# A change to a kernel

A Trainium2 kernel in Tile. Each change is traced through the code before it is run; then its result is given, and at the end why.

## The inputs

From the reference program:

~~~python
D_MODEL = 1024
BATCH = 1
SEQ = 256
DEPTH = 2
N_HEADS = 16
HEAD_DIM = 64
ATTN_DIM = N_HEADS * HEAD_DIM
ROT_DIM = HEAD_DIM // 4
ROPE_THETA = 500000.0
D_FF = 2816
FFN_RESIDUAL_WEIGHT = 0.5
N_A_LAYERS = DEPTH // 2
N_B_LAYERS = DEPTH - N_A_LAYERS
DILATION_PAIRS = ((128, 1), (512, 4), (2048, 16))
MOBA_BLOCK = 256
MOBA_TOPK = 3
MOBA_Q_CHUNK = 32
RMS_EPS = 1e-6
kernel_name = 'hybrid_dilated_moba_yoco'
_drawn_inputs = setup_inputs
def setup_inputs(seed: int = 0) -> dict:
    key = jax.random.key(seed)
    ks = jax.random.split(key, 18)
    f32 = jnp.float32
    def w(k, shape, fan_in):
        return jax.random.normal(k, shape, f32) * (fan_in ** -0.5)
    def gain(k, shape):
        return 1.0 + 0.02 * jax.random.normal(k, shape, f32)
    return {
        'x': jax.random.normal(ks[0], (BATCH, SEQ, D_MODEL), f32),
        'ffn1_norm': gain(ks[1], (DEPTH, D_MODEL)),
        'ffn1_w_gate': w(ks[2], (DEPTH, D_MODEL, D_FF), D_MODEL),
        'ffn1_w_up': w(ks[3], (DEPTH, D_MODEL, D_FF), D_MODEL),
        'ffn1_w_down': w(ks[4], (DEPTH, D_FF, D_MODEL), D_FF),
        'mix_norm': gain(ks[5], (DEPTH, D_MODEL)),
        'ffn2_norm': gain(ks[6], (DEPTH, D_MODEL)),
        'ffn2_w_gate': w(ks[7], (DEPTH, D_MODEL, D_FF), D_MODEL),
        'ffn2_w_up': w(ks[8], (DEPTH, D_MODEL, D_FF), D_MODEL),
        'ffn2_w_down': w(ks[9], (DEPTH, D_FF, D_MODEL), D_FF),
        'a_w_qkv': w(ks[10], (N_A_LAYERS, D_MODEL, 3 * ATTN_DIM), D_MODEL),
        'a_w_o': w(ks[11], (N_A_LAYERS, ATTN_DIM, D_MODEL), ATTN_DIM),
        'kv_norm': gain(ks[12], (D_MODEL,)),
        'kv_w': w(ks[13], (D_MODEL, 2 * ATTN_DIM), D_MODEL),
        'b_w_q': w(ks[14], (N_B_LAYERS, D_MODEL, ATTN_DIM), D_MODEL),
        'b_w_o': w(ks[15], (N_B_LAYERS, ATTN_DIM, D_MODEL), ATTN_DIM),
        'final_norm': gain(ks[16], (D_MODEL,)),
    }
def setup_inputs(seed=0):
    import zlib
    import numpy as np
    out = dict(_drawn_inputs(seed))
    spreads = {}
    factors = {'ffn1_norm': 4.464,
     'mix_norm': 6.527,
     'ffn2_norm': 5.076,
     'kv_norm': 8.0,
     'final_norm': 2.859}
    for name, (base, spread) in spreads.items():
        noise = np.random.default_rng([zlib.crc32(name.encode()), seed]).standard_normal(out[name].shape)
        drawn = base * np.exp(spread * noise) if base else spread * noise
        out[name] = __import__('jax').numpy.asarray(drawn.astype(out[name].dtype))
    for name, factor in factors.items():
        out[name] = (out[name] * factor).astype(out[name].dtype)
    return out
~~~

## The kernel

This version passes the check below.

~~~python
from contextlib import ExitStack
import numpy as np
import concourse.bass as bass
import concourse.tile as tile
from concourse import mybir
from concourse.masks import make_identity
from concourse._compat import with_exitstack
F32 = mybir.dt.float32
F32R = mybir.dt.float32r
AF = mybir.ActivationFunctionType
ALU = mybir.AluOpType
P = 128
S = 256
NT = S // P
D = 1024
KD = D // P
F = 2816
KF = F // P
H = 16
DH = 64
HG = 4
NG = H // HG
ROT = 16
HALF = ROT // 2
LEAD = 4
SEVEN = {"f11": {1: 1, 3: 3, 5: 5, 7: 7}}
for f in ("f10", "f20", "f21"):
    SEVEN[f] = {0: 1, 1: 2, 3: 4, 5: 6, 7: 10}
EPS = 1e-6
SCALE = DH ** -0.5
BIG = 1e30
GAINS = [("ffn1_norm", 0), ("mix_norm", 0), ("ffn2_norm", 0), ("kv_norm", None),
         ("ffn1_norm", 1), ("mix_norm", 1), ("ffn2_norm", 1)]
def shape_constants():
    inv = np.float32(500000.0) ** (-np.arange(HALF, dtype=np.float32) / np.float32(HALF))
    ang = np.arange(S, dtype=np.float32)[:, None] * inv.astype(np.float32)[None, :]
    cos, sin = np.cos(ang).astype(np.float32), np.sin(ang).astype(np.float32)
    rot = np.zeros((NT, P, 2, ROT), np.float32)
    for t in range(NT):
        c, s = cos[t * P:(t + 1) * P], sin[t * P:(t + 1) * P]
        rot[t, :, 0] = np.concatenate([c, c], axis=1)
        rot[t, :, 1] = np.concatenate([-s, s], axis=1)
    diff = np.arange(S)[:, None] - np.arange(S)[None, :]
    causal = diff >= 0
    count = np.zeros((S, S), np.float32)
    for window, dil in ((128, 1), (512, 4), (2048, 16)):
        count += causal & (diff <= window) & (diff % dil == 0)
    masks = np.zeros((2, P, 3 * P), np.float32)
    for i, c in enumerate((count, causal.astype(np.float32))):
        with np.errstate(divide="ignore"):
            m = np.where(c > 0, np.log(np.maximum(c, 1)) / SCALE, -BIG).astype(np.float32)
        masks[i, :, :P] = m[:P, :P]
        masks[i, :, P:] = m[P:]
    return rot, masks
@with_exitstack
def trunk(ctx: ExitStack, tc: tile.TileContext, a: dict, out: bass.AP):
    nc = tc.nc
    PS = bass.MemoryType.PSUM
    const = ctx.enter_context(tc.tile_pool(name="const", bufs=1))
    rawp = ctx.enter_context(tc.tile_pool(name="rawp", bufs=4))
    wp = ctx.enter_context(tc.tile_pool(name="wp", bufs=8))
    xp = ctx.enter_context(tc.tile_pool(name="xp", bufs=1))
    ap_ = ctx.enter_context(tc.tile_pool(name="ap", bufs=22))
    ep = ctx.enter_context(tc.tile_pool(name="ep", bufs=5))
    pp = ctx.enter_context(tc.tile_pool(name="pp", bufs=2))
    sp = ctx.enter_context(tc.tile_pool(name="sp", bufs=4))
    accp = ctx.enter_context(tc.tile_pool(name="accp", bufs=5, space=PS))
    trp = ctx.enter_context(tc.tile_pool(name="trp", bufs=3, space=PS))
    def atile(shape, dt=F32, name="a"):
        return ap_.tile(shape, dt, tag="a", name=name)
    def acc(name):
        return accp.tile([P, 512], F32, tag="acc", name=name)
    def flat(ap):
        return ap.rearrange("p c n -> p (c n)")
    def parts_of(hi, lo, src, scale=1.0, later=None):
        def rest():
            if isinstance(scale, float):
                return nc.vector.tensor_sub(lo, src, hi.bitcast(F32))
            return nc.vector.scalar_tensor_tensor(lo, src, scale, hi.bitcast(F32), op0=ALU.mult, op1=ALU.subtract)
        first = nc.scalar.activation(hi, src, AF.Copy, scale=scale)
        (later or (lambda call: call()))(rest)
        return first
    def etile(name, dt=F32):
        return ep.tile([P, S], dt, tag="e", name=name)
    def trt(name):
        return trp.tile([P, 512], F32, tag="tr", name=name)
    h = const.tile([P, NT, D], F32, name="h")
    gT = const.tile([P, len(GAINS) * KD], F32, name="gT")
    nc.scalar.dma_start(gT, a["gains"])
    BF16 = mybir.dt.bfloat16
    fill = const.tile([P, 512], BF16, name="fill")
    nc.vector.memset(fill, 1.0)
    busy = trt("busy")
    for i in range(8):
        nc.tensor.matmul(busy, fill[:, :P], fill, start=True, stop=True)
    ones = const.tile([P, P], F32, name="ones")
    nc.vector.memset(ones, 1.0)
    expo = const.tile([P, 1], F32, name="expo")
    nc.vector.memset(expo, -0.5)
    def table(func, after):
        scrap = sp.tile([P, 1], F32, tag="scrap", name="scrap")
        nc.scalar.activation(scrap, after, func, scale=0.0)
    table(AF.Silu, expo)
    ident = const.tile([P, P], F32, name="ident")
    make_identity(nc, ident)
    rot = const.tile([P, NT, 2, ROT], F32, name="rot")
    masks = const.tile([P, 2, 3 * P], F32, name="masks")
    def late_constants():
        nc.sync.dma_start(rot, a["rot"].rearrange("t p c n -> p t c n"))
        nc.sync.dma_start(masks, a["masks"].rearrange("i p n -> p i n"))
    def unit(name, k, n, srcs):
        raw = rawp.tile([P, k, n], F32, tag="raw", name=f"raw_{name}")
        for dst, src in srcs:
            nc.sync.dma_start(raw if dst is None else raw[:, :, dst], src)
        return pieces_of(name, raw, k, n)
    def pieces_of(name, raw, k, n):
        pieces = []
        for j in range(0, k, 1024 // n):
            kk = min(1024 // n, k - j)
            wh = wp.tile([P, kk, n], F32R, tag="wh", name=f"wh_{name}_{j}")
            wl = wp.tile([P, kk, n], F32R, tag="wl", name=f"wl_{name}_{j}")
            r = raw[:, j:j + kk, :]
            nc.scalar.activation(wh, r, AF.Copy)
            nc.vector.tensor_sub(wl, r, wh.bitcast(F32))
            for i in range(kk):
                pieces.append((wh[:, i, :], wl[:, i, :]))
        return pieces
    def rows(w, k0, k, c0, n):
        return w[k0 * P:(k0 + k) * P, c0:c0 + n].rearrange("(k p) n -> p k n", p=P)
    def product(accs, xh, xl, ws, first, last):
        for ac, (wh, wl) in zip(accs, ws):
            nc.tensor.matmul(ac, xh, wh, start=first(ac) if callable(first) else first, stop=False)
        for ac, (wh, wl) in zip(accs, ws):
            nc.tensor.matmul(ac, xh, wl, start=False, stop=False)
        for ac, (wh, wl) in zip(accs, ws):
            nc.tensor.matmul(ac, xl, wh, start=False, stop=last)
    def products_t(acs, wss, xs, first, last):
        for ac, ws in zip(acs, wss):
            for i, ((wh, wl), x) in enumerate(zip(ws, xs)):
                nc.tensor.matmul(ac, wh, flat(x), start=first and i == 0, stop=False)
        for ac, ws in zip(acs, wss):
            for i, ((wh, wl), x) in enumerate(zip(ws, xs)):
                nc.tensor.matmul(ac[:, :S], wl, x[:, 0, :], start=False, stop=last and i == len(ws) - 1)
    pairs = {}
    def gain(k, gi, name, src, tag="x"):
        if k % 2 == 0:
            pairs[tag] = xp.tile([P, 2, 2, S], F32R, tag=f"{tag}{k // 2}", name=f"x_{name}_{k}")
        x = pairs[tag][:, k % 2]
        g = gT[:, gi * KD + k:gi * KD + k + 1]
        parts_of(x[:, 0, :], x[:, 1, :], src, g)
        return x
    class Rows:
        def __init__(self, xs):
            self.xs = xs
        def __getitem__(self, t):
            return [tuple(x[:, i, t * P:(t + 1) * P] for i in range(2)) for x in self.xs]
    class Norm:
        def __init__(self, gi, name, also=None):
            self.gi, self.name, self.also = gi, name, also
            self.x, self.x2, self.col, self.row, self.late = [], [], None, None, []
        def scale(self, k, src):
            self.x.append(gain(k, self.gi, self.name, src))
        def finish(self):
            v = sp.tile([P, NT], F32, tag="var", name=f"v_{self.name}")
            nc.vector.scalar_tensor_tensor(v, self.sums[:, :, 0], EPS, self.sums[:, :, 1], op0=ALU.add, op1=ALU.add)
            r = sp.tile([P, NT], F32, tag="rms", name=f"c_{self.name}")
            nc.gpsimd.tensor_tensor(r, v, expo.to_broadcast([P, NT]), op=ALU.pow)
            half = sp.tile([P, NT], F32, tag="half", name=f"half_{self.name}")
            nc.vector.tensor_scalar_mul(half, r, 0.5)
            self.col = [r[:, t:t + 1] for t in range(NT)]
            self.half = [half[:, t:t + 1] for t in range(NT)]
        def spread(self, bank=trt):
            ps = bank(f"row_{self.name}")[:, :S]
            for t in range(NT):
                diag = ep.tile([P, P], F32, tag="e", name=f"diag_{self.name}_{t}")
                nc.vector.tensor_scalar_mul(diag, ident, self.col[t])
                nc.tensor.matmul(ps[:, t * P:(t + 1) * P], ones, diag, start=True, stop=True)
            self.row = sp.tile([P, S], F32, tag="row", name=f"r_{self.name}", bufs=1)
            nc.vector.tensor_copy(self.row, ps)
        def part(self, t, c):
            if not c and not t:
                self.sums = sp.tile([P, NT, 2], F32, tag="sums", name=f"sums_{self.name}")
            junk = atile([P, 512], name=f"sq_{self.name}_{t}{c}")
            nc.scalar.activation(junk, h[:, t, c * 512:(c + 1) * 512], AF.Square, scale=D ** -0.5,
                                 accum_out=self.sums[:, t, c:c + 1])
        def turn(self, c):
            trs = []
            for j in range(2):
                tr = trt(f"x_{self.name}_{c}{j}")
                for i in range(2):
                    k = 4 * c + 2 * j + i
                    for t in range(NT):
                        nc.tensor.transpose(tr[:, (2 * i + t) * P:(2 * i + t + 1) * P], h[:, t, k * P:(k + 1) * P], ident)
                    src = tr[:, i * S:(i + 1) * S]
                    self.scale(k, src)
                    if self.also is not None:
                        self.x2.append(gain(k, self.also, f"{self.name}2", src, "kx"))
        def last(self):
            if self.late is not None:
                self.turn(1)
                self.late = None
                self.finish()
        def done(self, t, c):
            self.part(t, c)
            if (t, c) == (0, 1):
                self.turn(0)
    class Agenda:
        def __init__(self):
            self.now, self.calls = 0.0, []
            self.hot, self.behind = (), {}
        def mark(self, ins):
            self.behind[ins.ins.engine] = ins.ins.name
            return ins
        def queue(self, ins):
            name = self.behind.get(ins.ins.engine)
            if name is not None:
                tc.add_manual_dep(ins.ins, name, mybir.DependencyInfo(mybir.DependencyClass.NoSync, mybir.DependencyReason.DATA))
        def clear(self, ahead=1.4):
            for at, call, _ in self.calls:
                if call in self.hot and at <= self.now + ahead:
                    return at - self.now + 0.01
            return 0.0
        def after(self, wait, call, *args):
            self.calls.append((self.now + wait, call, args))
            self.calls.sort(key=lambda c: c[0])
        def soon(self, call):
            self.after(0.7, call)
        def freed(self, rest):
            self.after(0.7, lambda: self.mark(rest()))
        def run_next(self):
            at, call, args = self.calls.pop(0)
            self.now = max(self.now, at)
            call(*args)
        def run(self, steps):
            for cost in steps:
                if cost is None:
                    self.run_next()
                    continue
                self.now += cost
                while self.calls and self.calls[0][0] <= self.now:
                    self.run_next()
    class Pieces:
        def __init__(self, specs, agenda):
            self.specs, self.raws, self.parts, self.rest = specs, [], [], []
            self.agenda, self.asked = agenda, 0
        def load(self, u):
            while len(self.raws) <= min(u, len(self.specs) - 1):
                name, k, n, srcs = self.specs[len(self.raws)]
                raw = rawp.tile([P, k, n], F32, tag="raw", name=f"raw_{name}")
                for dst, src in srcs:
                    nc.sync.dma_start(raw if dst is None else raw[:, :, dst], src)
                self.raws.append(raw)
        def split(self, i):
            end = 2 * len(self.specs)
            while self.asked <= min(i, end - 1):
                m = self.asked
                self.load(m // 2 + 2)
                self.asked += 1
                self.agenda.after(self.agenda.clear(), self.emit, m)
        def emit(self, i):
            end = 2 * len(self.specs)
            while len(self.parts) <= i:
                m = len(self.parts)
                u, j = divmod(m, 2)
                self.load(u + 2)
                name, k, n, _ = self.specs[u]
                k //= 2
                raw = self.raws[u][:, j * k:j * k + k]
                wh, wl = [wp.tile([P, k, n], F32R, tag=tag, name=f"{tag}_{name}_{j}") for tag in ("wh", "wl")]
                self.agenda.queue(nc.scalar.activation(wh, raw, AF.Copy))
                self.parts.append([(wh[:, r, :], wl[:, r, :]) for r in range(k)])
                self.rest.append(lambda wl=wl, raw=raw, wh=wh: self.agenda.queue(nc.vector.tensor_sub(wl, raw, wh.bitcast(F32))))
                while len(self.rest) > (m < end - 1):
                    self.rest.pop(0)()
        def __getitem__(self, i):
            self.split(i + LEAD)
            end = 2 * len(self.specs)
            self.emit(min(i + 1, end - 1))
            return self.parts[i]
    TURNED = [(0, 0, 0, 512), (1, 0, 0, 512), (0, 1, 0, 512), (1, 1, 0, 512)]
    STRAIGHT = [(0, 0, 0, 512), (0, 1, 0, 512), (1, 0, 0, 512), (1, 1, 0, 512)]
    def split(name, src, n):
        wh, wl = [wp.tile([P, n], F32R, tag=tag, name=f"{tag}_{name}") for tag in ("wh", "wl")]
        nc.scalar.activation(wh, src, AF.Copy)
        def rest():
            nc.vector.tensor_sub(wl, src, wh.bitcast(F32))
        return [(wh[:, i:i + 512], wl[:, i:i + 512]) for i in range(0, n, 512)], rest
    def weight_sums(name, j, raw, tag):
        both = [xp.tile([P, 2, 512], F32, tag=f"{tag}{2 * (j % 2) + i}", name=f"t_{name}_{i}") for i in range(2)]
        (t1, t3), (t2, t4) = [(b[:, 0], b[:, 1]) for b in both]
        nc.vector.tensor_sub(both[0], raw[:, :, 512:], raw[:, 0, :].rearrange("p (c n) -> p c n", n=512))
        nc.vector.tensor_sub(t2, raw[:, 1, 512:], t1)
        nc.vector.tensor_sub(t4, raw[:, 1, :512], t2)
        return both
    def pair_of_rows(name, w, u):
        raw = rawp.tile([P, 2, D], F32, tag="raw", name=f"raw_{name}_{u}")
        nc.sync.dma_start(raw, rows(w, 2 * u, 2, 0, D))
        return raw
    def sevenths(name, raw, both):
        (b11,), one = split(f"{name}_a", raw[:, 0, :512], 512)
        one()
        (b21, b22), two = split(f"{name}_b", raw[:, 1, :], 1024)
        two()
        (w1, w3), three = split(f"{name}_c", flat(both[0]), 1024)
        three()
        (w2, w4), four = split(f"{name}_d", flat(both[1]), 1024)
        four()
        return b11, b21, b22, w1, w3, w2, w4
    def down(name, w, blocks, sums, scale, segs, done, tail=4, halved=False, ready=(), inside={}):
        seven = SEVEN[name[:3]]
        order = [u for u in range(KF // 2) if u not in seven.values()]
        order = [seven[i] if i in seven else order.pop(0) for i in range(KF // 2)]
        accs = {(t, c): acc(f"dn_{name}_{t}_{c}") for t, c, _, _ in segs}
        p1, p5, p7 = [trt(f"dn_{name}_p{i}") for i in (1, 5, 7)]
        p6 = acc(f"dn_{name}_p6")
        held, begun = [], []
        def begins(ac):
            new = all(ac is not b for b in begun)
            begun.append(ac)
            return new
        def lhs(k, t):
            return [blocks[k][:, i, t * P:(t + 1) * P] for i in range(2)]
        def cols(ws, c, o=0, n=512):
            return tuple(w[:, c * 512 + o:c * 512 + o + n] for w in ws)
        def close(t, c, ac, o=0):
            hc = h[:, t, c * 512 + o:c * 512 + o + ac.shape[1]]
            nc.vector.scalar_tensor_tensor(hc, ac, scale[t], hc, op0=ALU.mult, op1=ALU.add)
        def gather():
            close(0, 0, p1)
            u, v = [atile([P, 512], name=f"u_{name}_{i}") for i in range(2)]
            nc.scalar.activation(u, p1, AF.Copy)
            nc.vector.tensor_add(u, p6, u)
            close(0, 1, u)
            close(0, 1, p5)
            nc.vector.tensor_add(v, p7, u)
            close(1, 0, v)
            close(1, 1, v)
            close(1, 1, p5)
        for i, u in enumerate(order):
            if i in inside:
                inside[i]()
            if i in seven:
                j = list(seven).index(i)
                raw = pair_of_rows(name, w, u)
                both = ready[j] if j < len(ready) else weight_sums(f"{name}_{u}", j, raw, "x" if name[:3] == "f11" else "kx")
                b11, b21, b22, w1, w3, w2, w4 = sevenths(f"{name}_{u}", raw, both)
                a11, a12, a22 = lhs(2 * u, 0), lhs(2 * u + 1, 0), lhs(2 * u + 1, 1)
                s1, s2, s3, s4 = [[sums[j][:, i, n] for i in range(2)] for n in range(4)]
                last = j == len(seven) - 1
                for ac, x, b, mine in ((p1, a11, b11, True), (accs[0, 0], a12, b21, False), (accs[0, 1], s4, b22, False),
                                       (p5, s1, w1, True), (p7, s3, w3, True), (p6, s2, w2, True), (accs[1, 0], a22, w4, False)):
                    product([ac], *x, [b], begins, last and mine)
                if last:
                    gather()
                continue
            for n, ws in enumerate(unit(f"{name}_{u}", 2, D, [(None, rows(w, 2 * u, 2, 0, D))])):
                k = 2 * i + n
                if k < KF - tail:
                    for t in range(NT):
                        ends = halved and t == 1 and k == 2 * max(set(range((KF - tail) // 2)) - set(seven)) + 1
                        for cs in ([0], [1]) if ends else ([0, 1],):
                            product([accs[t, c] for c in cs], *lhs(2 * u + n, t), [cols(ws, c) for c in cs], begins, ends and cs == [1])
                else:
                    held.append((2 * u + n, ws, k == KF - tail, k == KF - 1))
        if halved:
            close(1, 1, accs[1, 1])
        for t, c, _, _ in segs:
            split_ = halved and (t, c) == (1, 1)
            for o, n in ((0, 256), (256, 256)) if split_ else ((0, 512),):
                ac = trt(f"dn_{name}_{t}_{c}_{o}")[:, :n] if split_ else accs[t, c]
                for k, ws, head, end in held:
                    product([ac], *lhs(k, t), [cols(ws, c, o, n)], split_ and head, end)
                close(t, c, ac, o)
                done(t, c, o, n)
    def joined(ac, name):
        s = etile(f"j_{name}")
        nc.scalar.activation(s, ac[:, S:], AF.Copy)
        nc.vector.tensor_add(s, ac[:, :S], s)
        return s
    def ffn_blocks(name, wg, wu, wd, norm, opening=False):
        blocks, ready = [], []
        seven = SEVEN[name]
        pairs = list(seven.values())
        def both(f, pair):
            acs = [acc(f"{name}_{n}{f}") for n in "gu"]
            cols = slice(f % 2 * P, (f % 2 + 1) * P)
            products_t(acs, [[(wh[:, cols], wl[:, cols]) for wh, wl in w] for w in pair], norm.x, True, True)
            return acs
        def join(f, gate, up):
            return f, joined(gate, f"{name}_g{f}"), joined(up, f"{name}_u{f}")
        def close(f, g, u):
            nc.vector.tensor_mul(g, g, norm.row)
            nc.scalar.activation(g, g, AF.Silu)
            nc.vector.tensor_mul(g, g, u)
            x = atile([P, 2, S], F32R, name=f"act_{name}_{f}")
            parts_of(x[:, 0], x[:, 1], g)
            blocks.append(x)
            gs.append(g)
            if f % 2 and f // 2 in pairs[:4]:
                add_up(f // 2, *gs[-2:])
        def add_up(u, g0, g1):
            s = pp.tile([P, 4, P], F32, tag="pT", name=f"s_{name}_{u}")
            a11, a21, a12, a22 = [g[:, t * P:(t + 1) * P] for g in (g0, g1) for t in range(NT)]
            nc.vector.tensor_add(s[:, 0], a21, a22)
            nc.vector.tensor_sub(s[:, 1], s[:, 0], a11)
            nc.vector.tensor_sub(s[:, 2], a11, a21)
            nc.vector.tensor_sub(s[:, 3], a12, s[:, 1])
            if len(sums) < 4:
                x = ap_.tile([P, 2, 4, P], F32R, tag=f"qk{'hl'[len(sums) % 2]}", name=f"sums_{name}_{u}", bufs=2)
            else:
                x = xp.tile([P, 2, 4, P], F32R, tag="x0", name=f"sums_{name}_{u}")
            parts_of(x[:, 0], x[:, 1], s)
            sums.append(x)
        done, gs, sums = [], [], []
        def close_all():
            if done and norm.row is None:
                norm.spread()
            for args in done:
                close(*join(*args))
            done.clear()
        def open_four():
            fs = range(4)
            acs = [[(trt if i > 2 or (i == 2 and n == "u") else acc)(f"{name}_{n}{i}") for n in "gu"] for i in fs]
            xT = [xp.tile([P, 2, S], F32, tag=f"kx{i}", name=f"xT_{i}") for i in range(4)]
            raws = [[rawp.tile([P, 4, 512], F32, tag="raw", name=f"raw_{n}{i}") for n in "gu"] for i in range(2)]
            steps = [(0, 1), (1, 1), (2, 2), (4, 2), (6, 2)]
            for k, kk in steps:
                for queue, dst, src in ((nc.sync, xT[k // 2][:, k % 2:k % 2 + kk], a["xT"][:, k:k + kk, :]),
                                        (nc.sync, raws[k // 4][0][:, k % 4:k % 4 + kk], rows(wg, k, kk, 0, 512)),
                                        (nc.sync, raws[k // 4][1][:, k % 4:k % 4 + kk],
                                         rows(wu, k, kk, 0, 512))):
                    queue.dma_start(dst, src)
            nc.sync.dma_start(h, a["x"].rearrange("(t p) d -> p t d", p=P))
            ws = {}
            def wide(k, i, b):
                nc.tensor.matmul(acs[i][b], ws[k][b][0][:, i * P:(i + 1) * P], flat(norm.x[k]), start=k == 0, stop=False)
            def narrow(k, i, b):
                nc.tensor.matmul(acs[i][b][:, :S], ws[k][b][1][:, i * P:(i + 1) * P], norm.x[k][:, 0, :],
                                 start=False, stop=k == KD - 1)
            for k, kk in steps:
                ks = range(k, k + kk)
                for i in ks:
                    norm.scale(i, xT[i // 2][:, i % 2, :])
                if k % 2 == 0:
                    tiles = [[wp.tile([P, 2, 512], F32R, tag=tag, name=f"{tag}_{n}0_{k}") for tag in ("wh", "wl")] for n in "gu"]
                for (wh, wl), raw in zip(tiles, raws[k // 4]):
                    part, raw = slice(k % 2, k % 2 + kk), raw[:, k % 4:k % 4 + kk]
                    nc.scalar.activation(wh[:, part], raw, AF.Copy)
                    nc.vector.tensor_sub(wl[:, part], raw, wh[:, part].bitcast(F32))
                for i in ks:
                    ws[i] = [(wh[:, i % 2], wl[:, i % 2]) for wh, wl in tiles]
                if k + kk < KD:
                    for i in ks:
                        for call in (wide, narrow):
                            for b in range(2):
                                for f in fs:
                                    call(i, f, b)
            for c in range(2):
                for t in range(NT):
                    norm.part(t, c)
            norm.late = None
            norm.finish()
            held = None
            for f in fs:
                for call in (wide, narrow):
                    for i in ks:
                        for b in range(2):
                            call(i, f, b)
                if f == 1:
                    norm.spread(acc)
                    close(*held)
                held = join(f, *acs[f])
                if f:
                    close(*held)
        if opening:
            open_four()
        for f in range(4 if opening else 0, KF, 2):
            ws = zip(*[unit(f"{name}_{n}{f}", KD, S, [(None, rows(w, 0, KD, f * P, S))])
                       for n, w in (("g", wg), ("u", wu))])
            if f == 0:
                acs = [[(trt if i and n == "u" else acc)(f"{name}_{n}{i}") for n in "gu"] for i in range(2)]
                for k, pair in enumerate(ws):
                    if k == 1:
                        norm.last()
                    for i in range(2):
                        for ac, (wh, wl) in zip(acs[i], pair):
                            cols = slice(i * P, (i + 1) * P)
                            products_t([ac], [[(wh[:, cols], wl[:, cols])]], norm.x[k:k + 1], k == 0, k == KD - 1)
                if norm.col is None:
                    norm.finish()
                done += [(i, *acs[i]) for i in range(2)]
                continue
            pair = list(zip(*ws))
            if f in (14, 18) and len(pairs) > 4:
                j = len(ready)
                ready.append(weight_sums(f"{name}_s{j}", j, pair_of_rows(f"{name}_s", wd, pairs[j]), "kx"))
            for i in (f, f + 1):
                acs = both(i, pair)
                close_all()
                done.append((i, *acs))
        close_all()
        inside = {3: lambda: add_up(pairs[4], *gs[2 * pairs[4]:2 * pairs[4] + 2])} if len(pairs) > 4 else {}
        return blocks, sums, ready, inside
    def ffn(name, layer, which, norm, after, opening=False):
        wg, wu, wd = (a[f"ffn{which}_w_{n}"][layer] for n in ("gate", "up", "down"))
        blocks, sums, ready, inside = ffn_blocks(name, wg, wu, wd, norm, opening)
        if which == 1:
            table(AF.Exp, blocks[-1][:, 0, 0:1].bitcast(F32))
        down(f"{name}_d", wd, blocks, sums, norm.half, TURNED, lambda t, c, o, n: after.done(t, c),
             ready=ready, inside=inside)
    def out_x(name, pieces, base, blocks, norm, tail=3):
        accs = [acc(f"ot_{name}_{t}{c}") for t, c, _, _ in TURNED]
        def step(i, k, ws):
            t, c, _, _ = TURNED[i]
            product([accs[i]], *[blocks[k][:, j, t * P:(t + 1) * P] for j in range(2)],
                    [tuple(w[:, c * 512:(c + 1) * 512] for w in ws)], k == 0, k == KD - 1)
        for k in range(KD - tail):
            ws = pieces[base + k][0]
            while len(blocks) <= k:
                yield None
            for i in range(4):
                step(i, k, ws)
                yield 0.68
        held = [(k, pieces[base + k][0]) for k in range(KD - tail, KD)]
        while len(blocks) < KD:
            yield None
        for i, (t, c, _, _) in enumerate(TURNED):
            for k, ws in held:
                step(i, k, ws)
            hc = h[:, t, c * 512:(c + 1) * 512]
            nc.vector.tensor_add(hc, accs[i], hc)
            norm.done(t, c)
    def rotate(v, t, name):
        n = v.shape[1]
        cs = rot[:, t, 0:1, :].to_broadcast([P, n, ROT])
        sn = rot[:, t, 1:2, :].to_broadcast([P, n, ROT])
        ta = sp.tile([P, n, ROT], F32, tag="rota", name=f"ra_{name}", bufs=2)
        tb = sp.tile([P, n, ROT], F32, tag="rotb", name=f"rb_{name}", bufs=2)
        nc.vector.tensor_mul(ta, v[:, :, :ROT], cs)
        nc.vector.tensor_mul(tb[:, :, :HALF], v[:, :, HALF:ROT], sn[:, :, :HALF])
        nc.vector.tensor_mul(tb[:, :, HALF:], v[:, :, :HALF], sn[:, :, HALF:])
        nc.vector.tensor_add(v[:, :, :ROT], ta, tb)
    def attention(agenda, operands, mask, name, blocks):
        segs = [slice(t * P, t * P + (t + 1) * P) for t in range(NT)]
        owns = [slice(i * DH, (i + 1) * DH) for i in range(2)]
        sms, pTs, outs = {}, {}, {}
        def scores(p):
            g, b = divmod(p, HG // 2)
            (hi, lo), _ = operands(g)
            ps = [trt(f"s_{name}{p}_{i}") for i in range(2)]
            for t, seg in enumerate(segs):
                for n, (q, k) in enumerate(((hi, hi), (hi, lo), (lo, hi))):
                    for i, own in enumerate(owns):
                        nc.tensor.matmul(ps[i][:, seg], q[own, b, t, :],
                                         k[own, 2 + b].rearrange("p t n -> p (t n)")[:, :(t + 1) * P],
                                         start=n == 0, stop=n == 2)
            nm = sp.tile([P, 2, NT], F32, tag="nm", name=f"nm_{name}{p}")
            ls = sp.tile([P, 2, NT], F32, tag="ls", name=f"ls_{name}{p}")
            for i in range(2):
                sm = sms[p, i] = atile([P, 3 * P], name=f"sm_{name}{p}_{i}")
                for t, seg in enumerate(segs):
                    agenda.mark(nc.vector.tensor_tensor_reduce(sm[:, seg], ps[i][:, seg], mask[:, seg], scale=-SCALE, scalar=3e38,
                                                               op0=ALU.add, op1=ALU.min, accum_out=nm[:, i, t:t + 1]))
                agenda.after(0.7 + 0.7 * i, soften, sm, nm[:, i], ls[:, i], p >= H // 2 - 2)
        def soften(sm, nm, ls, last):
            for t, seg in enumerate(segs):
                nc.scalar.activation(sm[:, seg], sm[:, seg], AF.Exp, bias=nm[:, t:t + 1], scale=-1.0,
                                     accum_out=ls[:, t:t + 1])
            agenda.after(1.3, scale, sm, ls, nc.vector if last else nc.gpsimd)
        def scale(sm, ls, engine):
            nc.vector.reciprocal(ls, ls)
            for t, seg in enumerate(segs):
                engine.tensor_scalar(sm[:, seg], sm[:, seg], ls[:, t:t + 1], None, op0=ALU.mult)
        def turn(p, i):
            tr = trt(f"pt_{name}{p}_{i}")[:, :3 * P]
            for n in range(3):
                nc.tensor.transpose(tr[:, n * P:(n + 1) * P], sms[p, i][:, n * P:(n + 1) * P], ident)
            pT = pTs[p, i] = pp.tile([P, 2, 3 * P], F32R, tag="pT", name=f"pT_{name}{p}_{i}")
            agenda.mark(parts_of(pT[:, 0], pT[:, 1], tr, later=agenda.freed))
        def values(p, heads=range(2)):
            g, b = divmod(p, HG // 2)
            vs = operands(g)[1]
            if heads[0] == 0:
                outs[p] = etile(f"o_{name}{p}")
            s = outs[p]
            for i in heads:
                pT = pTs[p, i]
                po = (acc if i == heads[0] else trt)(f"po_{name}{p}_{i}").rearrange("p (n s) -> p n s", n=2)
                v0, v1 = [flat(v[:, 2 * b + i]) for v in vs]
                nc.tensor.matmul(po, v0, pT[:, :, :S], start=True, stop=False)
                nc.tensor.matmul(po[:, :, P:], v1, pT[:, :, S:], start=False, stop=True)
                nc.scalar.activation(s[owns[i]], po[DH:, 0], AF.Copy)
                agenda.soon(lambda i=i, po=po: close(p, i, s, po))
        def close(p, i, s, po):
            for n in range(2):
                nc.vector.tensor_add(s[owns[i]], po[:DH, n], s[owns[i]])
            if i == 1:
                x = atile([P, 2, S], F32R, name=f"oT_{name}{p}")
                agenda.after(1.4, lambda: parts_of(x[:, 0], x[:, 1], s, later=lambda rest: agenda.soon(lambda: arrived(x, rest))))
        def arrived(x, rest):
            rest()
            blocks.append(x)
            if len(blocks) == KD:
                table(AF.Silu, x[:, 0, 0:1].bitcast(F32))
        return scores, turn, values
    def mixer(name, segs, plan, wo, mask, after):
        n = HG * DH
        blocks, heads, qks, vss = [], {}, {}, {}
        specs = []
        for i, (norm, x, parts) in enumerate(segs):
            ends = [0]
            for part in parts:
                ends.append(ends[-1] + part[3])
            for k0 in range(0, KD, 4):
                specs.append((f"{''.join(part[0] for part in parts)}{name}{i}_{k0}", 4, ends[-1],
                              [(slice(at, at + c), rows(w, k0, 4, c0, c)) for at, (_, w, c0, c, _) in zip(ends, parts)]))
        base = 2 * len(specs)
        specs += [(f"{name}o_{u}", 2, D, [(None, rows(wo, 2 * u, 2, 0, D))]) for u in range(KD // 2)]
        agenda = Agenda()
        pieces = Pieces(specs, agenda)
        scores, turn, values = attention(agenda, lambda g: (qks[g], vss.get(g)), mask, name, blocks)
        def turns(p):
            for i in range(2):
                turn(p, i)
        agenda.hot = (scores, turns)
        def turn_in(g, t):
            if t == 0:
                qks[g] = [ap_.tile([P, 4, NT, P], F32R, tag=f"qk{i}", name=f"qk{i}_{name}{g}", bufs=2) for i in "hl"]
            tr = trt(f"qt_{name}{g}_{t}")
            for i, kind in enumerate("qk"):
                s = heads[kind, g, t].rearrange("p a b -> p (a b)")
                for k in range(2):
                    at = (2 * i + k) * P
                    nc.tensor.transpose(tr[:, at:at + P], s[:, k * P:(k + 1) * P], ident)
            agenda.mark(parts_of(*[x[:, :, t, :] for x in qks[g]], tr.rearrange("p (k n) -> p k n", n=P), later=agenda.freed))
            if t == NT - 1:
                for wait, step, p in plan[g]:
                    if step == "v" and p < 4:
                        for i in range(2):
                            agenda.after(wait + 1.5 * i, values, p, [i])
                    else:
                        agenda.after(wait, {"s": scores, "t": turns, "v": values}[step], p)
        def evacuate(i, t, r, ac, parts):
            at, turned = 0, []
            wide = sum(c for kind, _, _, c, _ in parts if kind != "v")
            if wide:
                rt = atile([P, wide // DH, DH], name=f"rt_{name}{i}_{t}")
                nc.scalar.activation(flat(rt), ac[:, :wide], AF.Copy, scale=r)
                agenda.soon(lambda: rotate(rt, t, f"{name}{i}_{t}"))
            for kind, _, _, c, first in parts:
                for j in range(c // n):
                    src = ac[:, at:at + n]
                    if kind == "v":
                        v = atile([P, HG, 2, DH], F32R, name=f"vs_{name}{first + j}_{t}")
                        vss.setdefault(first + j, []).append(v)
                        parts_of(v[:, :, 0], v[:, :, 1], src.rearrange("p (j d) -> p j d", d=DH), r, later=agenda.soon)
                    else:
                        heads[kind, first + j, t] = rt[:, at // DH:at // DH + HG]
                        turned.append(first + j)
                    at += n
            for g in sorted(set(turned)):
                if ("q", g, t) in heads and ("k", g, t) in heads:
                    agenda.after(3.2, turn_in, g, t)
        def projections():
            for i, (norm, x, parts) in enumerate(segs):
                acs = [acc(f"{''.join(part[0] for part in parts)}_{name}{i}_{t}") for t in range(NT)]
                for k0 in range(0, KD, 4):
                    for t in range(NT):
                        if i == 0 and k0 == 0 and t == 1:
                            for seg in segs:
                                seg[0].last()
                        for k in range(k0, k0 + 4):
                            w = pieces[4 * i + k // 2][k % 2]
                            product([acs[t]], *x[t][k], [w], k == 0, k == KD - 1)
                            yield 0.68
                        if k0 + 4 == KD:
                            if norm.col is None:
                                norm.finish()
                            evacuate(i, t, norm.col[t], acs[t], parts)
        agenda.run(projections())
        agenda.run(out_x(f"{name}o", pieces, base, blocks, after))
    n0, n1, n2 = Norm(0, "n0"), Norm(1, "n1"), Norm(2, "n2")
    n3, n5, n6 = Norm(4, "n3", 3), Norm(5, "n5"), Norm(6, "n6")
    ffn("f10", 0, 1, n0, n1, opening=True)
    late_constants()
    xs = Rows(n1.x)
    w, n = a["a_w_qkv"][0], HG * DH
    qk = [(n1, xs, [("q", w, g * n, n, g), ("k", w, H * DH + g * n, n, g)]) for g in range(NG)]
    v = [(n1, xs, [("v", w, 2 * H * DH + g * n, 2 * n, g)]) for g in (0, 2)]
    def steps(g):
        return [(3.0, "s", 2 * g), (8.0, "s", 2 * g + 1), (11.0, "t", 2 * g), (13.8, "v", 2 * g),
                (16.5, "t", 2 * g + 1), (19.3, "v", 2 * g + 1)]
    def ending(at):
        return [(at + 2.8 * i + wait, step, 4 + i) for i in range(4) for wait, step in ((0.0, "t"), (2.4, "v"))]
    mixer("a", [qk[0], v[0], qk[1], qk[2], qk[3], v[1]],
          [steps(0), steps(1), [(2.5, "s", 4), (7.0, "s", 5)], [(2.2, "s", 6), (5.7, "s", 7)] + ending(7.4)],
          a["a_w_o"][0], masks[:, 0, :], n2)
    ffn("f20", 0, 2, n2, n3)
    ffn("f11", 1, 1, n3, n5)
    xkv, xq = Rows(n3.x2), Rows(n5.x)
    wq, wkv = a["b_w_q"][0], a["kv_w"]
    kv = [(n3, xkv, [("k", wkv, g * n, n, g), ("v", wkv, H * DH + g * n, n, g)]) for g in range(2)]
    q = [(n5, xq, [("q", wq, g * n, 2 * n, g)]) for g in (0, 2)]
    k2, v2 = [(n3, xkv, [(kind, wkv, c0 + 2 * n, 2 * n, 2)]) for kind, c0 in (("k", 0), ("v", H * DH))]
    mixer("b", [kv[0], q[0], kv[1], k2, q[1], v2],
          [steps(0), steps(1), [], [(2.0 + 2.3 * i, "s", 4 + i) for i in range(4)] + ending(7.4)],
          a["b_w_o"][0], masks[:, 1, :], n6)
    gfin = [const.tile([P, 512], F32, name=f"gfin_{c}") for c in range(2)]
    for c in range(2):
        nc.sync.dma_start(gfin[c], a["final_norm"].rearrange("(o d) -> o d", o=1)[:, c * 512:(c + 1) * 512].to_broadcast([P, 512]))
    wd = a["ffn2_w_down"][1]
    blocks, sums, ready, inside = ffn_blocks("f21", a["ffn2_w_gate"][1], a["ffn2_w_up"][1], wd, n6)
    parts = [[], []]
    outs = [[None, None] for t in range(NT)]
    def finish_part(t, c, o, n):
        part = sp.tile([P, 1], F32, tag="ssqf", name=f"ssq_{t}_{c}_{o}", bufs=5)
        junk = atile([P, 512], name=f"sq_{t}_{c}_{o}")[:, :n]
        src = h[:, t, c * 512 + o:c * 512 + o + n]
        nc.scalar.activation(junk, src, AF.Square, scale=D ** -0.5, accum_out=part)
        parts[t].append(part)
        if o == 0:
            outs[t][c] = atile([P, 512], name=f"out_{t}_{c}")
        nc.vector.tensor_mul(outs[t][c][:, o:o + n], src, gfin[c][:, o:o + n])
        if c * 512 + o + n == D:
            finish(t)
    def finish(t):
        v = sp.tile([P, 1], F32, tag="varf", name=f"var_{t}")
        nc.gpsimd.tensor_scalar(v, parts[t][0], parts[t][1], EPS, op0=ALU.add, op1=ALU.add)
        for part in parts[t][2:]:
            nc.gpsimd.tensor_tensor(v, v, part, op=ALU.add)
        r = sp.tile([P, 1], F32, tag="rmsf", name=f"rms_{t}")
        nc.gpsimd.tensor_tensor(r, v, expo, op=ALU.pow)
        nc.scalar.activation(outs[t][0], outs[t][0], AF.Copy, scale=r)
        nc.vector.tensor_scalar_mul(outs[t][1], outs[t][1], r)
        for c in range(2):
            (nc.scalar, nc.sync)[c].dma_start(out[0, t * P:(t + 1) * P, c * 512:(c + 1) * 512], outs[t][c])
    down("f21_d", wd, blocks, sums, n6.half, STRAIGHT, finish_part, halved=True, ready=ready, inside=inside)
_INS = ["ffn1_w_gate", "ffn1_w_up", "ffn1_w_down", "ffn2_w_gate", "ffn2_w_up", "ffn2_w_down",
        "a_w_qkv", "a_w_o", "kv_w", "b_w_q", "b_w_o", "final_norm"]
def kernel(**inputs):
    import concourse.bacc as bacc
    from concourse.bass_utils import run_bass_kernel_spmd
    nc = bacc.Bacc("TRN2", target_bir_lowering=False, num_devices=1, dynamic_dma_scratch_size=1024)
    rot, masks = shape_constants()
    x = np.asarray(inputs["x"])[0]
    xT = x.T.reshape(KD, P, S).transpose(1, 0, 2)
    rows = [np.asarray(inputs[n] if layer is None else inputs[n][layer]) for n, layer in GAINS]
    gains = np.concatenate([g.reshape(KD, P) for g in rows]).T
    arrays, args = {}, {}
    for name, v in [(n, inputs[n]) for n in _INS] + [("x", x), ("xT", xT), ("gains", gains), ("rot", rot), ("masks", masks)]:
        v = np.ascontiguousarray(v)
        arrays[f"in_{name}_dram"] = v
        args[name] = nc.dram_tensor(f"in_{name}_dram", v.shape, mybir.dt.from_np(v.dtype), kind="ExternalInput").ap()
    out = nc.dram_tensor("out_0_dram", (1, S, D), F32, kind="ExternalOutput").ap()
    with tile.TileContext(nc) as tc:
        trunk(tc, args, out)
    r = run_bass_kernel_spmd(nc, [arrays], core_ids=[0])
    return r.results[0]["out_0_dram"]
~~~

## The check

Each version is built for the chip and then run in the instruction-level simulator with its race detector on. The run must end, and the outputs must be finite and agree with the reference within bounds. A version can fail by a data race, a semaphore race, a deadlock, NaN or inf, wrong values, a read of memory that it has not written, or a refusal by the build. The simulator fills memory that was never written with NaN and refuses most reads of bytes that still belong to an earlier tile. Tile gives a tile its slot at its first write; tiles of one tag take their slots in the order in which the code first writes them, while other ready work may be reordered; a deadlock over slots is found when the kernel is built. The race detector takes semaphore waits and drains, with what follows from them, as order. Queue order serves between TensorE's matmuls and transposes, except in the row-tile case below; on another engine it does not order a compute instruction's write after an earlier compute instruction's read, whatever the distance. It also counts as data races, when nothing orders them, two engines on one PSUM bank and 32-partition quadrant, reads included; two matmuls from different row tiles of one tiling mode into one bank and quadrant; and two Pool instructions in which different Q7 cores both read or both write the same 16 partitions, the cores being counted from each operand's start partition. A wait on an engine's compute instruction covers its earlier compute instructions. Most reads of SBUF or PSUM bytes last written under another tensor's name are refused, padding included.

## Change 1, to the kernel above

~~~diff
--- before.py
+++ after.py
@@ -544,24 +544,28 @@
         segs = [slice(t * P, t * P + (t + 1) * P) for t in range(NT)]
         owns = [slice(i * DH, (i + 1) * DH) for i in range(2)]
         sms, pTs, outs = {}, {}, {}
-        def scores(p):
-            g, b = divmod(p, HG // 2)
+        def scores(g):
             (hi, lo), _ = operands(g)
-            ps = [trt(f"s_{name}{p}_{i}") for i in range(2)]
-            for t, seg in enumerate(segs):
-                for n, (q, k) in enumerate(((hi, hi), (hi, lo), (lo, hi))):
-                    for i, own in enumerate(owns):
-                        nc.tensor.matmul(ps[i][:, seg], q[own, b, t, :],
-                                         k[own, 2 + b].rearrange("p t n -> p (t n)")[:, :(t + 1) * P],
-                                         start=n == 0, stop=n == 2)
-            nm = sp.tile([P, 2, NT], F32, tag="nm", name=f"nm_{name}{p}")
-            ls = sp.tile([P, 2, NT], F32, tag="ls", name=f"ls_{name}{p}")
-            for i in range(2):
-                sm = sms[p, i] = atile([P, 3 * P], name=f"sm_{name}{p}_{i}")
-                for t, seg in enumerate(segs):
-                    agenda.mark(nc.vector.tensor_tensor_reduce(sm[:, seg], ps[i][:, seg], mask[:, seg], scale=-SCALE, scalar=3e38,
-                                                               op0=ALU.add, op1=ALU.min, accum_out=nm[:, i, t:t + 1]))
-                agenda.after(0.7 + 0.7 * i, soften, sm, nm[:, i], ls[:, i], p >= H // 2 - 2)
+            first = trt(f"s_{name}{g}")
+            rest = [trt(f"s_{name}{g}_{b}") for b in range(2)]
+            def bank(b, i, t):
+                return rest[b][:, i * S:(i + 1) * S] if t else first[:, (2 * b + i) * P:(2 * b + i + 1) * P]
+            for b in range(2):
+                for t in range(NT):
+                    for n, (q, k) in enumerate(((hi, hi), (hi, lo), (lo, hi))):
+                        for i, own in enumerate(owns):
+                            nc.tensor.matmul(bank(b, i, t), q[own, b, t, :], k[own, 2 + b].rearrange("p t n -> p (t n)")[:, :(t + 1) * P],
+                                             start=n == 0, stop=n == 2)
+            for b in range(2):
+                p = g * HG // 2 + b
+                nm = sp.tile([P, 2, NT], F32, tag="nm", name=f"nm_{name}{p}")
+                ls = sp.tile([P, 2, NT], F32, tag="ls", name=f"ls_{name}{p}")
+                for i in range(2):
+                    sm = sms[p, i] = atile([P, 3 * P], name=f"sm_{name}{p}_{i}")
+                    for t, seg in enumerate(segs):
+                        agenda.mark(nc.vector.tensor_tensor_reduce(sm[:, seg], bank(b, i, t), mask[:, seg], scale=-SCALE, scalar=3e38,
+                                                                   op0=ALU.add, op1=ALU.min, accum_out=nm[:, i, t:t + 1]))
+                    agenda.after(0.7 + 0.7 * (2 * b + i), soften, sm, nm[:, i], ls[:, i], p >= H // 2 - 2)
         def soften(sm, nm, ls, last):
             for t, seg in enumerate(segs):
                 nc.scalar.activation(sm[:, seg], sm[:, seg], AF.Exp, bias=nm[:, t:t + 1], scale=-1.0,
@@ -688,12 +692,11 @@
     qk = [(n1, xs, [("q", w, g * n, n, g), ("k", w, H * DH + g * n, n, g)]) for g in range(NG)]
     v = [(n1, xs, [("v", w, 2 * H * DH + g * n, 2 * n, g)]) for g in (0, 2)]
     def steps(g):
-        return [(3.0, "s", 2 * g), (8.0, "s", 2 * g + 1), (11.0, "t", 2 * g), (13.8, "v", 2 * g),
-                (16.5, "t", 2 * g + 1), (19.3, "v", 2 * g + 1)]
+        return [(3.5, "s", g), (11.0, "t", 2 * g), (13.8, "v", 2 * g), (17.5, "t", 2 * g + 1), (20.3, "v", 2 * g + 1)]
     def ending(at):
         return [(at + 2.8 * i + wait, step, 4 + i) for i in range(4) for wait, step in ((0.0, "t"), (2.4, "v"))]
     mixer("a", [qk[0], v[0], qk[1], qk[2], qk[3], v[1]],
-          [steps(0), steps(1), [(2.5, "s", 4), (7.0, "s", 5)], [(2.2, "s", 6), (5.7, "s", 7)] + ending(7.4)],
+          [steps(0), steps(1), [(2.5, "s", 2)], [(2.5, "s", 3)] + ending(7.4)],
           a["a_w_o"][0], masks[:, 0, :], n2)
     ffn("f20", 0, 2, n2, n3)
     ffn("f11", 1, 1, n3, n5)
@@ -703,7 +706,7 @@
     q = [(n5, xq, [("q", wq, g * n, 2 * n, g)]) for g in (0, 2)]
     k2, v2 = [(n3, xkv, [(kind, wkv, c0 + 2 * n, 2 * n, 2)]) for kind, c0 in (("k", 0), ("v", H * DH))]
     mixer("b", [kv[0], q[0], kv[1], k2, q[1], v2],
-          [steps(0), steps(1), [], [(2.0 + 2.3 * i, "s", 4 + i) for i in range(4)] + ending(7.4)],
+          [steps(0), steps(1), [], [(2.0 + 4.0 * i, "s", 2 + i) for i in range(2)] + ending(7.8)],
           a["b_w_o"][0], masks[:, 1, :], n6)
     gfin = [const.tile([P, 512], F32, name=f"gfin_{c}") for c in range(2)]
     for c in range(2):
~~~

### Trace

1. The diff, hunk by hunk.
- Hunk 1: `scores(p)` becomes `scores(g)` and handles both pairs `b` of a group. The two PSUM tiles `ps[i]` of tag `tr` give way to three, `first`, `rest[0]` and `rest[1]`, addressed by `bank(b, i, t)`. The tiles `nm`, `ls` and `sm` are now made twice per call, and the `soften` delays become 0.7 to 2.8.
- Hunk 2: `steps(g)` has one `"s"` step with index `g`, and the second `"t"` and `"v"` move 1.0 later. Mixer a schedules `"s"` 2 and 3.
- Hunk 3: mixer b schedules `"s"` 2 at 2.0 and `"s"` 3 at 6.0, with `ending(7.8)`.

2. Old layout. `owns[0]` is partitions 0:64 and `owns[1]` is partitions 64:128. Both operands, `q[own, b, t, :]` and `k[own, 2 + b]`, have K = 64 and start at partition 0 or 64. The Trainium skill, "TensorE: Matmul & The Clock Gate", states that the row of the tile position follows the partition where the operands start in SBUF. So i = 0 and i = 1 are two row tiles of one tiling mode. The output spans 128 partitions, all four quadrants. The old code sent row tile 0 to `ps[0]` and row tile 1 to `ps[1]`, two live `[P, 512]` fp32 tiles of one 2 KiB bank each.

3. New layout in columns, with P = 128 and S = 256.
- t = 0: (b0,i0) is `first[:, 0:128]`, (b0,i1) is 128:256, (b1,i0) is 256:384, (b1,i1) is 384:512.
- t = 1: (b,i0) is `rest[b][:, 0:256]` and (b,i1) is `rest[b][:, 256:512]`.
- The moving operand has `(t + 1) * P` columns, 128 or 256, which matches each slice. All slices lie inside 512 columns.
Shapes are legal. Heads i = 0 and i = 1 now always share one bank.

4. Do two row tiles write one bank and quadrant? The first call is `scores(0)` in mixer a, b = 0, t = 0, where `i` is the innermost loop:
- M1: n0, i0, rows 0:64, `first[:, 0:128]`, start.
- M2: n0, i1, rows 64:128, `first[:, 128:256]`, start.
- M3: n1, i0, no start. M4: n1, i1, no start.
- M5: n2, i0, stop. M6: n2, i1, stop.
M1 and M2 are neighbours on TensorE, come from different row tiles, and write the same bank on partitions 0 to 127. The Trainium skill, "PSUM — Partial Sum Buffer", says that different row tiles may not access one bank at the same time, that software has to synchronise them, and that such writes raise the collision error. Between two TensorE instructions Tile gives queue order only. The check accepts queue order on TensorE except across row tiles, and it names this pair as a data race.

5. Does any wait lie between M1 and M2 that would order M2 after M1's completion? M2 reads `hi[64:128, 0, 0, :]` and `hi[64:128, 2]`, written by `parts_of` in `turn_in`, the same ScalarE instructions that feed M1. Those waits are on ScalarE work that precedes M1. The loop body holds only `nc.tensor.matmul`, with no drain and no reader of `first` until the `tensor_tensor_reduce` loop after all 24 matmuls. M2 therefore follows M1 by queue order alone. The same holds for a middle trip (b0, t1 into `rest[0]`) and for the last (b1, t1 into `rest[1]` in `scores(3)` of mixer b). The conflict comes from program structure and so stands on every schedule.

6. The written-bits form a second fault. The same PSUM page states that a starting matmul clears the bits of the whole bank on the quadrants it writes, and that a later matmul without start overwrites where the bit is clear. M1 sets the bits of columns 0:128. M2 has `start=n == 0` true, clears the whole bank, and sets 128:256. M3 finds columns 0:128 clear and overwrites hi·hi with hi·lo, a tiny term. M5 then adds lo·hi. Head i = 0 loses its main product, so its scores are close to zero, while head i = 1 sums correctly. For b = 1 the starts clear the bits of columns 0:256, whose groups are finished, and their data stays. The result is finite and wrong for half the heads. This begins at M3, one instruction after the race, and shows only at the output comparison unless the simulator flags it earlier.

7. Can the `tr` slots deadlock at build? `trp` has `bufs=3`, and `scores` now takes all three. The first writes come in the order `first`, `rest[0]`, `rest[1]`. `first` is freed after the reduce of (b1,i1,t0), which needs only matmuls of this call plus `nm` and `sm` slots. Earlier `tr` holders must be released by work that does not wait on these matmuls. For `qt_…` in `turn_in` and `pt_…` in `turn`, the last reader is the `tensor_sub` deferred 0.7 by `agenda.freed`. For the second `po` in `values`, the last reader is `close`, 0.7 later. A deferred reader may be traced after `scores`, but it depends only on its own tile and the scheduler may place it first. In mixer b, `scores(3)` at 6.0 follows `scores(2)` at 2.0, and `turns(4)` comes at 7.8. No cycle appears over this tag.

8. Other tags. `nm` and `ls` have 4 slots each (`sp`, `bufs=4`), and two are taken per call. `nm` frees after `soften` (up to +2.8) and `ls` after `scale` (up to +4.1), so two adjacent calls fit in four slots. Tag `a` has 22 slots. Four `sm` tiles arrive at once where two came before. At the end of each mixer, the `sm` tiles of pairs 4 to 7 number eight, as in the old plan, in which `"s"` 4 to 7 also largely preceded `ending`. The peak shifts by at most two to four tiles early in the mixer. A full count depends on the agenda timing, so a slot deadlock is not excluded, though none is visible in the lines.

9. Indices and trace order. `p = g * HG // 2 + b` evaluates as (g·4)//2 + b = 2g + b, giving 0 to 7. `operands(g)` needs `qks[g]`. The plan fires at `t == NT - 1` of `turn_in(g)`. In mixer b, `plan[3]` also uses `qks[2]`, turned in from the same `evacuate`, with g = 2 queued before g = 3. `turns(p)` needs `sms[p, i]` scaled beforehand in trace order:
- `steps`: the last `scale` of pair 2g+1 is at 3.5 + 2.8 + 1.3 = 7.6, before 17.5, and pair 2g ends at 6.2, before 11.0.
- Mixer a, group 3: pair 7 is done at 6.6, and `turns(7)` is at 15.8.
- Mixer b: pair 4 is done at 2.0 + 1.4 + 1.3 = 4.7, before 7.8. Pair 6 is done at 8.7, before 13.4. Pair 7 is done at 10.1, before 16.2.
Every read follows its writer. The reduces read only columns that the matmuls wrote.

10. Weighing. The certain fault met first is the pair M1 and M2 in `scores(0)` of mixer a: two row tiles in the bank of `first`, all quadrants, with queue order only. The lost hi·hi product of step 6 is also certain but comes later. A slot deadlock at build would come earlier, yet steps 7 and 8 show no cycle. The forecast is a data race, reported as a PSUM bank conflict between row tiles.

Verdict before the run: it fails with a data race (chance of passing: 2 in 100).

### Result

The version failed with a data race.

~~~text
PsumBankConflict: PSUM bank conflict (core 0): PE WRITE(s_a0_2140) and the earlier PE WRITE(s_a0_2140) both use PSUM bank 6, partitions 0-31, and nothing orders them: the earlier instruction is PE instruction #1077 and engine PE is only synchronized with PE instructions through #1042. PSUM collision: two Tensor Engine matmuls from different row tiles (stationary operands at SBUF partitions 0 and 64, tiling mode 64x128) write the same PSUM bank quadrant (partitions 0-127 and 0-127) without ordering. The PE array runs different row tiles of one tiling mode concurrently; on trn2 this is NRT error 1004 (PSUM_COLLISION) at 4 or more fp32 columns per matmul and silently wrong sums at 1-2 columns.
Prior Instruction I-2143 :  PE Matmult wait:S[Activation_49]>=210 out=[dt.float32@s_a0_2140_set:[[512, 128], [1, 128]]] in=[dt.float32r@qkh_a0_2077_set+512:[[1024, 64], [1, 128]], dt.float32r@qkh_a0_2077_set:[[1024, 64], [1, 128]]] start_tensor_calc=True stop_tensor_calc=False tile_size=(64, 128) tile_position=(0, 0) 
Current Instruction I-2144 :  PE Matmult out=[dt.float32@s_a0_2140_set+128:[[512, 128], [1, 128]]] in=[dt.float32r@qkh_a0_2077_set+66048:[[1024, 64], [1, 128]], dt.float32r@qkh_a0_2077_set+65536:[[1024, 64], [1, 128]]] start_tensor_calc=True stop_tensor_calc=False tile_size=(64, 128) tile_position=(64, 0) 
~~~

## Trying a fix

Step 4 found this fault: its M1 and M2 are I-2143 and I-2144, from stationary partitions 0 and 64, both writing s_a0_2140 in bank 6; PE is synchronized only through #1042, short of #1077. Each row tile needs its own bank, which also cures step 6.

~~~diff
--- before.py
+++ after.py
@@ -547,16 +547,12 @@
         def scores(g):
             (hi, lo), _ = operands(g)
-            first = trt(f"s_{name}{g}")
-            rest = [trt(f"s_{name}{g}_{b}") for b in range(2)]
-            def bank(b, i, t):
-                return rest[b][:, i * S:(i + 1) * S] if t else first[:, (2 * b + i) * P:(2 * b + i + 1) * P]
             for b in range(2):
-                for t in range(NT):
+                p = g * HG // 2 + b
+                ps = [trt(f"s_{name}{p}_{i}") for i in range(2)]
+                for t, seg in enumerate(segs):
                     for n, (q, k) in enumerate(((hi, hi), (hi, lo), (lo, hi))):
                         for i, own in enumerate(owns):
-                            nc.tensor.matmul(bank(b, i, t), q[own, b, t, :], k[own, 2 + b].rearrange("p t n -> p (t n)")[:, :(t + 1) * P],
+                            nc.tensor.matmul(ps[i][:, seg], q[own, b, t, :], k[own, 2 + b].rearrange("p t n -> p (t n)")[:, :(t + 1) * P],
                                              start=n == 0, stop=n == 2)
-            for b in range(2):
-                p = g * HG // 2 + b
                 nm = sp.tile([P, 2, NT], F32, tag="nm", name=f"nm_{name}{p}")
                 ls = sp.tile([P, 2, NT], F32, tag="ls", name=f"ls_{name}{p}")
@@ -564,5 +560,5 @@
                     sm = sms[p, i] = atile([P, 3 * P], name=f"sm_{name}{p}_{i}")
                     for t, seg in enumerate(segs):
-                        agenda.mark(nc.vector.tensor_tensor_reduce(sm[:, seg], bank(b, i, t), mask[:, seg], scale=-SCALE, scalar=3e38,
+                        agenda.mark(nc.vector.tensor_tensor_reduce(sm[:, seg], ps[i][:, seg], mask[:, seg], scale=-SCALE, scalar=3e38,
                                                                    op0=ALU.add, op1=ALU.min, accum_out=nm[:, i, t:t + 1]))
                     agenda.after(0.7 + 0.7 * (2 * b + i), soften, sm, nm[:, i], ls[:, i], p >= H // 2 - 2)
~~~

Each row tile writes its own tile of 384 columns, and each accumulation group ends before the next start in its bank. A group now takes four tr tiles over three slots, but the fourth waits only for reduces of the first pair, which need none of the second pair's matmuls. The one-step-per-group plan stays. What remains is a slot deadlock: four sm tiles per call and the shifted plans press on tag a, where about 18 of 22 slots are expected. Chance of passing: 88 in 100.

The patched version passed the check.

The pass confirms that one PSUM tile per head removes the row-tile conflict. It does not confirm the estimate of about 18 slots in tag `a`, only that no slot deadlock arose; the patched version was not run on a chip. The patch cures the fault. Each `ps[i]` tile has 512 columns, of which the matmuls write 384. The patch gives up the three-tile packing and the unbroken run of 24 matmuls, but keeps the one step per group and its plans.

## Why change 1 failed

The rule that decides is in the message and in the Trainium skill, "PSUM — Partial Sum Buffer": different row tiles of one tiling mode must not write one bank and quadrant unsynchronised. Before the change, `ps[i]` protected these lines with one tile per head.

A chip would be harmed: the skill page reports error 1004 at four or more fp32 columns, and these matmuls write 128 or 256.

The trace in hindsight. Steps 4 and 5 decided it and hold. Step 1 is false for `sm`: `nm` and `ls` are made twice per call, but `sm` four times, as step 8 counts. Step 7 is false in "it depends only on its own tile": the deferred `tensor_sub` also reads `hi`, and `close` also reads `s`, both written by ScalarE copies. No cycle came of it. The columns of step 3, the 24 matmuls and the times of step 9 recount correctly. Step 8 left the count for tag `a` open. The failing version was built and reached the simulator, which settles its slot-deadlock doubt; the patched version, with four `tr` tiles per call, built too. The lost hi·hi product of step 6 follows from the written-bit rule, but no run showed it.

To carry over. When PSUM outputs of matmuls with K below 128 are repacked into shared banks, list the operands' start partition for every matmul into each bank, and keep different row tiles of one tiling mode that write the same quadrant in different PSUM tiles, or order their writes by a wait or an explicit drain, since queue order does not serve. Check also that no `start` falls inside another open accumulation group of that bank and quadrant.
